# A change to a kernel

A Trainium2 kernel in raw Bass for eight cores. Each change is traced through the code before it is run; then its result is given, and at the end why.

## The inputs

From the reference program:

~~~python
D_MODEL = 1024
BATCH = 8
SEQ = 2048
DEPTH = 4
DEC_BATCH = 128
DEC_SEQ = 1
PAST_LEN = 16384
W_A = D_MODEL
W_B = D_MODEL
W_C = 2 * D_MODEL
POOL_WINDOWS = (2, 4, 8, 16)
POOL_GROUPS = 4
POOL_GW = W_A // POOL_GROUPS
POOL_CTX = 15
SGU_GROUPS = 4
SGU_GW = W_B // SGU_GROUPS
CHUNK = 128
CONV_WIDTH = 3
CONV_CTX = CONV_WIDTH - 1
N_MEM = 256
XA_HEADS = 4
XA_HD = D_MODEL // XA_HEADS
EPS = 1e-6
def setup_inputs(seed: int = 0) -> dict:
    key = jax.random.key(seed)
    ks = jax.random.split(key, 26)
    n_even = (DEPTH + 1) // 2
    n_odd = DEPTH // 2
    def nrm(k, shape, scale=1.0):
        return jax.random.normal(k, shape, jnp.float32) * scale
    return {
        "x_prompt": nrm(ks[0], (BATCH, SEQ, D_MODEL)),
        "x_sample": nrm(ks[1], (DEC_BATCH, DEC_SEQ, D_MODEL)),
        "mem_prompt": nrm(ks[2], (BATCH, N_MEM, D_MODEL)),
        "state_pool": nrm(ks[3], (n_even, DEC_BATCH, POOL_CTX, W_A)),
        "state_conv": nrm(ks[4], (n_odd, DEC_BATCH, CONV_CTX, W_C)),
        "cache_mem_k": nrm(ks[5], (DEPTH, DEC_BATCH, N_MEM, XA_HEADS, XA_HD)),
        "cache_mem_v": nrm(ks[6], (DEPTH, DEC_BATCH, N_MEM, XA_HEADS, XA_HD)),
        "norm_mix_g": 1.0 + nrm(ks[7], (DEPTH, D_MODEL), 0.05),
        "norm_xattn_g": 1.0 + nrm(ks[8], (DEPTH, D_MODEL), 0.05),
        "norm_mem_g": 1.0 + nrm(ks[9], (DEPTH, D_MODEL), 0.05),
        "w_in_ab": nrm(ks[10], (n_even, D_MODEL, 2 * W_A + 3 * W_B), D_MODEL ** -0.5),
        "pool_maps": nrm(ks[11], (n_even, POOL_GROUPS, POOL_GW, POOL_GW), POOL_GW ** -0.5),
        "pool_scale": 0.5 + nrm(ks[12], (n_even, W_A), 0.05),
        "sgu_w": nrm(ks[13], (n_even, SGU_GROUPS, CHUNK, CHUNK), CHUNK ** -0.5),
        "sgu_b": 1.0 + nrm(ks[14], (n_even, SGU_GROUPS, CHUNK), 0.1),
        "sgu_g": 1.0 + nrm(ks[15], (n_even, W_B), 0.05),
        "w_out_ab": nrm(ks[16], (n_even, W_A + W_B, D_MODEL), (W_A + W_B) ** -0.5),
        "w_in_c": nrm(ks[17], (n_odd, D_MODEL, 4 * W_C), D_MODEL ** -0.5),
        "conv_w": nrm(ks[18], (n_odd, CONV_WIDTH, W_C), CONV_WIDTH ** -0.5),
        "w_out_c": nrm(ks[19], (n_odd, W_C, D_MODEL), W_C ** -0.5),
        "w_q": nrm(ks[20], (DEPTH, D_MODEL, D_MODEL), D_MODEL ** -0.5),
        "w_k": nrm(ks[21], (DEPTH, D_MODEL, D_MODEL), D_MODEL ** -0.5),
        "w_v": nrm(ks[22], (DEPTH, D_MODEL, D_MODEL), D_MODEL ** -0.5),
        "w_o": nrm(ks[23], (DEPTH, D_MODEL, D_MODEL), D_MODEL ** -0.5),
        "norm_final_g": 1.0 + nrm(ks[24], (D_MODEL,), 0.05),
    }
~~~

## The kernel

This version passes the check below. Parts that the changes do not touch are left out, as marked.

~~~python
from contextlib import ExitStack
import numpy as np
import concourse.bass as bass
import concourse.mybir as mybir
from concourse.bass_utils import run_bass_kernel_spmd
F32 = mybir.dt.float32
BF16 = mybir.dt.bfloat16
I32 = mybir.dt.int32
AF = mybir.ActivationFunctionType
ALU = mybir.AluOpType
AX = mybir.AxisListType
NCORES = 8
D = 1024
SEQ = 2048
NS = 16
NT = SEQ + NS
DEPTH = 4
EPS = 1e-6
BLK = [(0, 512), (512, 512), (1024, 512), (1536, 256), (1792, 256 + NS)]
LEN = [512, 512, 512, 256, 256]
MIX = [0, 4, 1, 2, 3]
POOL_W = (2, 4, 8, 16)
NW = 8
NC = 4
HALO = 16
class Tally:
    def __init__(self):
        self.value = {}
        self.table = {}
        self.bank = {}
        self.sem = None
    def begin(self, sem):
        self.value = {}
        self.sem = sem
    def sig(self, name, *key):
        self.value[name] = self.value.get(name, 0) + 1
        self.table[key] = (name, self.value[name])
        return (self.sem[name] if self.sem else None), 1
    def dma(self, name, *key):
        self.value[name] = self.value.get(name, 0) + 16
        self.table[key] = (name, self.value[name])
        return (self.sem[name] if self.sem else None), 16
    def note(self, name, *key):
        self.table[key] = (name, self.value.get(name, 0))
    def at(self, *key):
        if self.sem is None:
            return None, 0
        name, value = self.table[key]
        return self.sem[name], value
class Waiter:
    def __init__(self, eng):
        self.eng = eng
        self.seen = {}
    def wait_ge(self, sem, value):
        if sem is None or self.seen.get(id(sem), 0) >= value:
            return
        self.seen[id(sem)] = value
        self.eng.wait_ge(sem, value)
class Dry:
    def then_inc(self, sem, n):
        return self
    def wait_ge(self, sem, value):
        return self
    def op(self, *args, **kw):
        return self
    matmul = transpose = activation = dma_start = memset = affine_select = iota = op
    tensor_copy = tensor_tensor = tensor_scalar = scalar_tensor_tensor = tensor_reduce = reciprocal = op
def build_program():
    nc = bass.Bass("TRN2", target_bir_lowering=False)
    def din(name, shape):
        return nc.dram_tensor(name, list(shape), F32, kind="ExternalInput").ap()
    def dout(name, shape):
        return nc.dram_tensor(name, list(shape), F32, kind="ExternalOutput").ap()
# ... lines 74 to 88 left out
    mn_d = nc.dram_tensor("mn", [DEPTH, 128, 2048], BF16, kind="Internal").ap()
    with ExitStack() as st:
        def sb(name, shape, dt):
            return st.enter_context(nc.sbuf_tensor(name, list(shape), dt))
        XP = sb("XP", [128, 8, NT], F32)
        H = sb("H", [128, 8, NT], BF16)
        YA = sb("YA", [128, 8, NT], BF16)
        WB = sb("WB", [128, NW, 2048], BF16)
        SCR = sb("SCR", [128, 4096], F32)
        SQ = sb("SQ", [128, 2, 1024], BF16)
        KV = sb("KV", [128, 4096], BF16)
        PADS = sb("PADS", [128, 4096], BF16)
        RS = sb("RS", [128, 2, 512], F32)
        GV = sb("GV", [128, 216], F32)
        onesb = sb("onesb", [128, 128], BF16)
        ident = sb("ident", [128, 128], BF16)
        INVT = sb("INVT", [128, 4, 16], F32)
        EO = sb("EO", [128, 800], F32)
        SE = sb("SE", [128, 256], F32)
        SPB = sb("SPB", [128, 256], BF16)
        VST = sb("VST", [128, 2], F32)
        NM = sb("NM", [128, 2, 4], F32)
        SM = sb("SM", [128, 2, 4], F32)
        RC = sb("RC", [128, 2, 4], F32)
        SN = sb("SN", [128, 3], F32)
        HD = sb("HD", [128, 2, 16], F32)
        PS2 = sb("PS2", [128, 2, NS], F32)
        WSC = sb("WSC", [16, 4], F32)
        EPSC = sb("EPSC", [128, 1], F32)
        PSA = st.enter_context(nc.psum_tensor("PSA", [128, 8, 512], F32))
        EOb = EO[:].bitcast(BF16)
        WT = EOb[:, 0:512].rearrange("p (g t) -> p g t", g=4)
        DG = EOb[0:16, 512:576].rearrange("p (g t) -> p g t", g=4)
        XO = EO[:, 288:544].rearrange("p (c x) -> p c x", c=8)
        CSUM = EO[:, 544:672].rearrange("p (c s) -> p c s", c=8)
        SCX = EO[:, 0:512].rearrange("p (c r s) -> p c r s", c=16, r=2)
        CO = EO[:, 512:800].rearrange("p (c x) -> p c x", c=16)
        SCb = SCR[:].bitcast(BF16)
        VN = SCb[:, 0:2048].rearrange("p (a c) -> p a c", a=2)
        JK = SCb[:, 2048:3072].rearrange("p (a c) -> p a c", a=2)
        GVT = SCR[:, 1536:2560]
        BS8 = SCR[:, 2560:3584].rearrange("p (c t) -> p c t", c=8)
        WTS = SCR[:, 3584:4096].rearrange("p (g t) -> p g t", g=4)
        SG = SCb[:, 0:2048].rearrange("p (a c) -> p a c", a=4)
        XA = SCR[:, 0:2112].rearrange("p (a j c) -> p a j c", a=2, j=2)
        PT1 = SCR[:, 2112:2640]
        PT2 = SCR[:, 2640:3168]
        POOLED = SQ[:].rearrange("p a (j c) -> p a j c", j=2)
        CG = SCR[:, 0:1024].rearrange("p (a c) -> p a c", a=2)
        CX = SCR[:, 1024:2052].rearrange("p (a c) -> p a c", a=2)
        CV = SCR[:, 2052:3076].rearrange("p (a c) -> p a c", a=2)
        KT = KV[:, 0:2048].rearrange("p (d m) -> p d m", d=8)
        VM = KV[:, 2048:4096].rearrange("p (a c) -> p a c", a=2)
        SPOOL = KV[:].bitcast(F32)[:, 0:1920].rearrange("p (c s r) -> p c s r", c=8, s=NS)
        QPAD = PADS[:, 0:2048].rearrange("p (c x) -> p c x", c=8)
        PPAD = PADS[:, 2048:4096].rearrange("p (c x) -> p c x", c=8)
        MNT = PADS[:, 2048:4096].rearrange("p (k m) -> p k m", k=8)
        MEM = PADS[:].bitcast(F32).rearrange("p (k m) -> p k m", k=8)
        MNS = SQ[:].rearrange("p a c -> p (a c)").rearrange("p (k m) -> p k m", k=8)
        NSV = SQ[:].rearrange("p a c -> p (a c)").bitcast(F32)[0:16, :]
        YAf = YA[:].rearrange("p a b -> p (a b)")
        QT = YAf[:, 0:4096].rearrange("p (d c) -> p d c", d=8)
        PT = YAf[:, 4096:8192].rearrange("p (d c) -> p d c", d=8)
        PTOK = YAf[:, 8192:12288].rearrange("p (t c) -> p t c", t=4)
        E32 = YAf[:, 12288:16384].bitcast(F32).rearrange("p (a c) -> p a c", a=2)
        def gcol(c):
            return GV[:, c:c + 1]
        def cols(b):
            t0, n = BLK[b]
            return slice(t0, t0 + n)
        def bankb(b):
            return PSA[:, b, :].bitcast(BF16)
        def cache_unit(k):
            return SCb[:, (k % NC) * 2048:(k % NC) * 2048 + 2048]
        def tiles(b):
            return [(BLK[b][0] + k * 128) // 128 for k in range(LEN[b] // 128)]
        def block_of(ti):
            return ti // 4 if ti < 12 else (3 if ti < 14 else 4)
        def stage_before(n):
            if n % 2:
                return ("ya out" if (n // 2) % 2 == 0 else "c1 out"), n // 2
            return "o out", n // 2 - 1
        def gain_base(n):
            return 112 if n == 2 * DEPTH else (32 if n % 2 else 0) + (n // 2) * 8
        FIRST = {1: (1, 0), 2: (1, 1), 4: (2, 0), 5: (2, 1), 7: (3, 0), 8: (3, 1), 10: (4, 0), 11: (4, 1),
                 13: ("mem", 0), 14: ("mem", 1)}
        T = Tally()
        T.rs = {}
        def pe_program(pe):
# ... lines 178 to 180 left out
            nw = [0]
            pend = []
            count = [0]
            def open_bank(b):
                if b in free:
                    q.wait_ge(*T.at(*free[b]))
            def next_bank(*key):
                b = ring[0]
                ring[0] = (b + 1) % 6
                T.bank[key] = b
                open_bank(b)
                return b
            def next_pair(*key):
                b = ring[0] + ring[0] % 2
                b = 0 if b == 6 else b
                ring[0] = (b + 2) % 6
                T.bank[key] = b
                open_bank(b)
                open_bank(b + 1)
                return b
            def weights(nk=8, ncol=256):
                n = nw[0]
                nw[0] += 1
                return n, WB[:, n % NW, 0:nk * ncol].rearrange("p (a b) -> p a b", a=nk)
            def loaded(w):
                q.wait_ge(*T.at("weights", w[0]))
                return w[1]
            def release(w):
                T.note("pe_done", "weights read", w[0])
            def norm_pair(n, b, p):
                width = 256 if n == "mem" else BLK[b][1]
                q.wait_ge(*T.at("square", n, b, p))
                if p == 0:
                    open_bank(7)
                for c in range(2):
                    mm = pe.matmul(PSA[:, 7, 0:width], lhsT=onesb[:], rhs=SQ[:, p % 2, c * width:(c + 1) * width],
                                   start=(p == 0 and c == 0), stop=(p == 3 and c == 1))
                mm.then_inc(*T.sig("pe_done", "norm sum", n, b, p))
                free[7] = ("norm ln", n, b)
            def step():
                count[0] += 1
                while pend and pend[0][0] + 3 <= count[0]:
                    norm_pair(*pend.pop(0)[1])
            def flush():
                while pend:
                    norm_pair(*pend.pop(0)[1])
            def group(key, w, c0, src, b, by, nk=8):
                n = BLK[b][1]
                wv = loaded(w)
                k = next_bank(*key)
                for kc in range(nk):
                    mm = pe.matmul(PSA[:, k, 0:n], lhsT=wv[:, kc, c0:c0 + 128], rhs=src[:, kc], start=(kc == 0), stop=(kc == nk - 1))
                mm.then_inc(*T.sig("pe_done", *key))
                free[k] = by
                step()
            def h_block(b):
                return H[:, :, cols(b)]
            def ya_block(b):
                return YA[:, :, cols(b)]
            def out_proj(tag, i, ready):
                for pr in range(4):
                    w = weights()
                    for jj in range(2):
                        fc = pr * 2 + jj
                        for b in range(5):
                            q.wait_ge(*T.at(*ready(b)))
                            group((tag, i, fc, b), w, jj * 128, ya_block(b), b, ("res", tag, i, fc, b))
                    release(w)
            def out_feature(tag, i, n, w, src, fc, b):
                group((tag, i, fc, b), w[fc // 2], (fc % 2) * 128, src, b, ("res", tag, i, fc, b))
                if fc % 2:
                    pend.append((count[0], (n, b, fc // 2)))
            def out_proj_blocks(tag, i, n, ready):
                w = [weights() for _ in range(4)]
                for b in MIX:
                    q.wait_ge(*T.at(*ready(b)))
                    for fc in range(8):
                        out_feature(tag, i, n, w, ya_block(b), fc, b)
                for u in w:
                    release(u)
            def mem_kv(i, pr):
                q.wait_ge(*T.at("mem norm loaded", i))
                w = weights()
                wv = loaded(w)
                k = next_bank("kv", i, 0, pr)
                for jj in range(2):
                    for kc in range(8):
                        mm = pe.matmul(PSA[:, k, jj * 256:(jj + 1) * 256], lhsT=wv[:, kc, jj * 128:(jj + 1) * 128], rhs=MNT[:, kc, :],
                                       start=(kc == 0), stop=(kc == 7))
                mm.then_inc(*T.sig("pe_done", "kv", i, 0, pr))
                free[k] = ("kv out", i, 0, pr)
                release(w)
                w = weights()
                wv = loaded(w)
                k = next_bank("kv", i, 1, pr)
                for mt in range(2):
                    for kc in range(8):
                        mm = pe.matmul(PSA[:, k, mt * 256:(mt + 1) * 256], lhsT=MNT[:, kc, mt * 128:(mt + 1) * 128], rhs=wv[:, kc, :],
                                       start=(kc == 0), stop=(kc == 7))
                mm.then_inc(*T.sig("pe_done", "kv", i, 1, pr))
                free[k] = ("kv out", i, 1, pr)
                release(w)
            def v_proj(i, ti, w):
                t0, m = ti * 128, (128 if ti < 16 else NS)
                q.wait_ge(*T.at("h", 2 * i, block_of(ti)))
                k = next_pair("v", i, ti)
                for qd in range(4):
                    wv = loaded(w[qd])
                    for kc in range(8):
                        mm = pe.matmul(PSA[0:m, k + qd // 2, (qd % 2) * 256:(qd % 2) * 256 + 256], lhsT=H[:, kc, t0:t0 + m],
                                       rhs=wv[:, kc, :], start=(kc == 0), stop=(kc == 7))
                mm.then_inc(*T.sig("pe_done", "v", i, ti))
                free[k] = free[k + 1] = ("v normed", i, ti)
# ... lines 294 to 307 left out
            def even_layer(i):
# ... lines 309 to 312 left out
                for ti in range(17):
                    v_proj(i, ti, w)
                    if i == 0 and ti in FIRST:
                        what, half = FIRST[ti]
                        for p in (2 * half, 2 * half + 1):
# ... lines 318 to 321 left out
                for u in w:
                    release(u)
                v_mix(i, 16)
                for pr in range(4):
                    wg, wu = weights(), weights()
                    for jj in range(2):
                        cc = pr * 2 + jj
                        for b in range(5):
                            group(("gb", i, cc, b), wg, jj * 128, h_block(b), b, ("gb silu", i, cc, b))
                            group(("u", i, cc, b), wu, jj * 128, h_block(b), b, ("yb", i, cc, b))
                    release(wg)
                    release(wu)
                out_proj("yb out", i, lambda b: ("yb", i, 7, b))
                def ya_map(g, b, wm):
                    q.wait_ge(*T.at("pooled", i, g, b))
                    for jj in range(2):
                        cc = g * 2 + jj
                        group(("map", i, cc, b), wm, jj * 128, POOLED[:, b % 2, :, 0:BLK[b][1]], b, ("ya", i, cc, b), nk=2)
                for g in range(4):
                    wx, wga, wm = weights(), weights(), weights(2, 256)
                    for b in range(5):
                        for jj in range(2):
                            group(("xa", i, g * 2 + jj, b), wx, jj * 128, h_block(b), b, ("xa copy", i, g * 2 + jj, b))
                        for jj in range(2):
                            group(("ga", i, g * 2 + jj, b), wga, jj * 128, h_block(b), b, ("ga silu", i, g * 2 + jj, b))
                        if b:
                            ya_map(g, b - 1, wm)
                    release(wx)
                    release(wga)
                    mem_kv(i, g)
                    ya_map(g, 4, wm)
                    release(wm)
                out_proj_blocks("ya out", i, 2 * i + 1, lambda b: ("ya", i, 7, b))
            def odd_layer(i):
                for half in range(2):
                    for pr in range(4):
                        w = [weights() for _ in range(4)]
                        for jj in range(2):
                            fc = half * 8 + pr * 2 + jj
                            for b in range(5):
                                q.wait_ge(*T.at("h", 2 * i, b))
                                group(("cg", i, fc, b), w[0], jj * 128, h_block(b), b, ("cg copy", i, fc, b))
                                group(("xc", i, fc, b), w[1], jj * 128, h_block(b), b, ("cx", i, fc, b))
                                group(("bg", i, fc, b), w[2], jj * 128, h_block(b), b, ("bg mult", i, fc, b))
                                group(("g", i, fc, b), w[3], jj * 128, h_block(b), b, ("g silu", i, fc, b))
                        for u in w:
                            release(u)
                        if half:
                            mem_kv(i, pr)
                    if half == 0:
                        out_proj("c0 out", i, lambda b: ("yc", i, 7, b))
                    else:
                        out_proj_blocks("c1 out", i, 2 * i + 1, lambda b: ("yc", i, 15, b))
            def q_proj(i, dc, b, w):
                q.wait_ge(*T.at("h", 2 * i + 1, b))
                group(("q", i, dc, b), w[dc // 2], (dc % 2) * 128, h_block(b), b, ("q copy", i, dc, b))
            def scores(i, ti):
                b = block_of(ti)
                c0 = ti * 128 - BLK[b][0]
                q.wait_ge(*T.at("q copy", i, 7, b))
                q.wait_ge(*T.at("kt", i, 3))
                k = next_pair("scores", i, ti)
                for h in range(4):
                    for dcc in range(2):
                        mm = pe.matmul(PSA[:, k + h // 2, (h % 2) * 256:(h % 2) * 256 + 256], lhsT=QT[:, 2 * h + dcc, c0:c0 + 128],
                                       rhs=KT[:, 2 * h + dcc, :], start=(dcc == 0), stop=(dcc == 1))
                mm.then_inc(*T.sig("pe_done", "scores", i, ti))
                free[k] = free[k + 1] = ("exp", i, ti)
            def p_transpose(i, ti):
                b = block_of(ti)
                tl = ti - BLK[b][0] // 128
                q.wait_ge(*T.at("p act", i, ti))
                q.wait_ge(*T.at("p dve", i, ti))
                k = next_bank("p transpose", i, ti)
                for j in range(8):
                    mm = pe.transpose(out=bankb(k)[:, j * 128:(j + 1) * 128], in_=PTOK[:, tl, j * 128:(j + 1) * 128], identity=ident[:])
                mm.then_inc(*T.sig("pe_done", "p transpose", i, ti))
                free[k] = ("pt", i, ti)
            def pv(i, dc, b):
                q.wait_ge(*T.at("pt", i, tiles(b)[-1]))
                q.wait_ge(*T.at("vm", i, 3))
                k = next_bank("pv", i, dc, b)
                for mt in range(2):
                    mm = pe.matmul(PSA[:, k, 0:LEN[b]], lhsT=VM[:, mt, dc * 128:(dc + 1) * 128], rhs=PT[:, 2 * (dc // 2) + mt, 0:LEN[b]],
                                   start=(mt == 0), stop=(mt == 1))
                mm.then_inc(*T.sig("pe_done", "pv", i, dc, b))
                free[k] = ("o", i, dc, b)
            def cache(i, k):
# ... lines 410 to 416 left out
                for c in range(2):
                    for h in range(4):
                        if k < NS:
                            mm = pe.matmul(PSA[32 * h:32 * h + 16, 6, 0:256], lhsT=QPAD[:, 2 * h + c, s * 16:(s + 1) * 16],
                                           rhs=cu[:, (2 * h + c) * 256:(2 * h + c + 1) * 256],
                                           start=(s == 0 and c == 0), stop=(s == NS - 1 and c == 1))
                        else:
                            mm = pe.matmul(PSA[32 * h:32 * h + 16, 6, 256:512], lhsT=PPAD[:, 2 * h + c, s * 16:(s + 1) * 16],
                                           rhs=cu[:, c * 1024 + h * 256:c * 1024 + (h + 1) * 256],
                                           start=(s == 0 and c == 0), stop=(s == NS - 1 and c == 1))
                mm.then_inc(*T.sig("pe_done", "cache read", i, k))
                free[6] = ("so", i)
            def sample_transpose(i, what):
                q.wait_ge(*T.at(what, i))
                k = next_bank(what + " transpose", i)
                for c in range(2):
                    mm = pe.transpose(out=bankb(k)[:, c * 128:(c + 1) * 128], in_=SPB[:, c * 128:(c + 1) * 128], identity=ident[:])
                mm.then_inc(*T.sig("pe_done", what + " transpose", i))
                free[k] = (("p pad", i) if what == "sp" else ("so back", i))
            def attention(i):
# ... lines 437 to 454 left out
                for b in range(4):
                    for dc in range(8):
                        if b < 3:
                            q_proj(i, dc, b + 1, wq)
                        if dc < len(tiles(b)):
                            p_transpose(i, tiles(b)[dc])
                        if b < 3 and dc % 2:
                            cache(i, k)
                            k += 1
                    if b == 2:
                        for u in wq:
                            release(u)
                    if b == 3:
                        flush()
# ... lines 469 to 477 left out
                    for fc in range(8):
                        if b < 3 and fc % 2 == 0 and fc // 2 < len(tiles(b + 1)):
                            scores(i, tiles(b + 1)[fc // 2])
                        if fc == 0:
                            q.wait_ge(*T.at("o", i, 6, b))
                            q.wait_ge(*T.at("o", i, 7, b))
                        out_feature("o out", i, n, wo, h_block(b), fc, b)
                        if (b in (0, 2) and fc % 2) or (b == 3 and fc < 6):
                            cache(i, k)
                            k += 1
                        if b == 1 and fc == 5:
                            sample_transpose(i, "sp")
                sample_transpose(i, "so")
# ... lines 491 to 493 left out
                for u in wo:
                    release(u)
            q.wait_ge(*T.at("constants"))
            for i in range(DEPTH):
# ... lines 498 to 503 left out
        def act_program(act):
            q = Waiter(act)
            sq_free = {}
            rs_free = {}
            nrs = [0]
            def evict(out, key, src, func, done, scale=1.0):
                q.wait_ge(*T.at(*key))
                act.activation(out=out, in_=src, func=func, scale=scale).then_inc(*T.sig("act_done", *done))
            def square(n, b, p):
                if n == "mem":
                    width, src = 256, MEM[:, 2 * p:2 * p + 2, :]
                    q.wait_ge(*T.at("mem loaded"))
                else:
                    width, src = BLK[b][1], XP[:, 2 * p:2 * p + 2, cols(b)]
                    if n:
                        tag, i = stage_before(n)
                        q.wait_ge(*T.at("res", tag, i, 2 * p + 1, b))
                    else:
                        q.wait_ge(*T.at("x loaded", b))
                if p % 2 in sq_free:
                    q.wait_ge(*T.at(*sq_free[p % 2]))
                act.activation(out=SQ[:, p % 2, 0:2 * width].rearrange("p (a c) -> p a c", a=2), in_=src, func=AF.Square).then_inc(
                    *T.sig("act_done", "square", n, b, p))
                sq_free[p % 2] = ("norm sum", n, b, p)
            def norm_rs(n, b):
                width = 256 if n == "mem" else BLK[b][1]
                r = nrs[0] % 2
                nrs[0] += 1
                T.rs[n, b] = r
                q.wait_ge(*T.at("norm sum", n, b, 3))
                if r in rs_free:
                    q.wait_ge(*T.at(*rs_free[r]))
                act.activation(out=RS[:, r, 0:width], in_=PSA[:, 7, 0:width], func=AF.Ln, bias=EPSC[:, 0:1], scale=1.0 / D).then_inc(
# ... lines 537 to 541 left out
            def out_proj_norms(n):
                for j, b in enumerate(MIX):
                    square(n, b, 0)
                    square(n, b, 1)
                    square(n, b, 2)
                    square(n, b, 3)
                    if j < 4:
                        norm_rs(n, b)
            def mem_kv(i, pr):
                for which in range(2):
                    k = T.bank.get(("kv", i, which, pr), 0)
                    if pr:
                        q.wait_ge(*T.at("kv stored", i, which, pr - 1))
                        q.wait_ge(*T.at("vm" if which else "kt", i, pr - 1))
                    elif i == 0:
                        q.wait_ge(*T.at("mem norm", DEPTH - 1))
                    evict(RS[:, which, :], ("kv", i, which, pr), PSA[:, k, :], AF.Copy, ("kv out", i, which, pr))
                    rs_free[which] = ("kv stored", i, which, pr)
            def even_layer(i):
# ... lines 561 to 566 left out
                for ti in range(17):
# ... lines 568 to 581 left out
                    act.activation(out=vst, in_=vst, func=AF.Exp, scale=-0.5).then_inc(*T.sig("act_done", "v rs", i, ti))
                    if i and ti == 0:
                        norm_rs(2 * i, 4)
                    if i == 0 and ti in FIRST:
                        what, half = FIRST[ti]
                        n, b = ("mem", 0) if what == "mem" else (0, what)
# ... lines 588 to 623 left out
            def odd_layer(i):
                cw0 = 120 + (i // 2) * 48
                for fc in range(16):
                    for b in range(5):
                        n, e = BLK[b][1], fc * 5 + b
                        k = T.bank.get(("cg", i, fc, b), 0)
                        if e >= 2:
                            q.wait_ge(*T.at("cx", i, (e - 2) // 5, (e - 2) % 5))
                        evict(CG[:, e % 2, 0:n], ("cg", i, fc, b), PSA[:, k, 0:n], AF.Copy, ("cg copy", i, fc, b))
                        if e == 0:
                            norm_rs(2 * i, 4)
                        if e >= 2:
                            q.wait_ge(*T.at("yc", i, (e - 2) // 5, (e - 2) % 5))
                        q.wait_ge(*T.at("conv halo", i, fc, b))
                        evict(CV[:, e % 2, 0:LEN[b]], ("cx", i, fc, b), CX[:, e % 2, 0:LEN[b]], AF.Copy, ("conv 0", i, fc, b),
                              scale=gcol(cw0 + fc))
                        k = T.bank.get(("g", i, fc, b), 0)
                        evict(YA[:, fc % 8, cols(b)], ("g", i, fc, b), PSA[:, k, 0:n], AF.Silu, ("g silu", i, fc, b))
                    if fc >= 8 and fc % 2:
                        mem_kv(i, (fc - 8) // 2)
                out_proj_norms(2 * i + 1)
            def q_copy(i, dc, b):
                k = T.bank.get(("q", i, dc, b), 0)
                n = BLK[b][1]
                evict(QT[:, dc, 0:n], ("q", i, dc, b), PSA[:, k, 0:n], AF.Copy, ("q copy", i, dc, b), scale=0.0625)
            def exp(i, ti):
                par, tl = ti % 2, ti - BLK[block_of(ti)][0] // 128
                k = T.bank.get(("scores", i, ti), 0)
                q.wait_ge(*T.at("max", i, ti))
                for h in range(4):
                    act.activation(out=E32[:, par, h * 256:(h + 1) * 256], in_=PSA[:, k + h // 2, (h % 2) * 256:(h % 2) * 256 + 256],
                                   func=AF.Exp, bias=NM[:, par, h:h + 1], accum_out=SM[:, par, h:h + 1]).then_inc(
                        *T.sig("act_done", "exp", i, ti))
            def p_norm(i, ti):
                par, tl = ti % 2, ti - BLK[block_of(ti)][0] // 128
                q.wait_ge(*T.at("sum inverse", i, ti))
                for h in (2, 3):
                    act.activation(out=PTOK[:, tl, h * 256:(h + 1) * 256], in_=E32[:, par, h * 256:(h + 1) * 256], func=AF.Copy,
                                   scale=RC[:, par, h:h + 1]).then_inc(*T.sig("act_done", "p act", i, ti))
            def o_copy(i, dc, b):
                k = T.bank.get(("pv", i, dc, b), 0)
                t0 = BLK[b][0]
                evict(H[:, dc, t0:t0 + LEN[b]], ("pv", i, dc, b), PSA[:, k, 0:LEN[b]], AF.Copy, ("o", i, dc, b))
            def attention(i):
# ... lines 668 to 682 left out
                for b in range(4):
                    if b < 3:
                        for dc in range(8):
                            q_copy(i, dc, b + 1)
                            if dc == 2 and b:
                                norm_rs(n, b - 1)
                    else:
# ... lines 690 to 692 left out
                    for tl in range(4):
                        if b < 3 and tl < len(tiles(b + 1)):
                            exp(i, tiles(b + 1)[tl])
                            p_norm(i, tiles(b + 1)[tl])
                        if b == 1 and tl == 0:
                            q.wait_ge(*T.at("s max", i))
                            act.activation(out=SE[:], in_=PSA[:, 6, 0:256], func=AF.Exp, bias=SN[:, 0:1], accum_out=SN[:, 1:2]).then_inc(
# ... lines 700 to 715 left out
        def dve_program(dve):
            q = Waiter(dve)
            last_body = []
            def h_chunk(n, b, kc):
                if kc == 0:
                    q.wait_ge(*T.at("norm rs", n, b))
                out = XP[:, kc, cols(b)] if n == 2 * DEPTH else H[:, kc, cols(b)]
                dve.scalar_tensor_tensor(out=out, in0=XP[:, kc, cols(b)], scalar=gcol(gain_base(n) + kc),
                                         in1=RS[:, T.rs.get((n, b), 0), 0:BLK[b][1]], op0=ALU.mult, op1=ALU.mult).then_inc(
                    *T.sig("dve_done", "h", n, b))
            def h_all(n, b):
                for kc in range(8):
                    h_chunk(n, b, kc)
            def residual(tag, i, fc, b):
                k = T.bank.get((tag, i, fc, b), 0)
                q.wait_ge(*T.at(tag, i, fc, b))
                dve.tensor_tensor(out=XP[:, fc, cols(b)], in0=PSA[:, k, 0:BLK[b][1]], in1=XP[:, fc, cols(b)], op=ALU.add).then_inc(
                    *T.sig("dve_done", "res", tag, i, fc, b))
            def out_proj(tag, i):
                for fc in range(8):
                    for b in range(5):
                        residual(tag, i, fc, b)
            def out_proj_blocks(tag, i, n):
                for j, b in enumerate(MIX):
                    for fc in range(8):
                        residual(tag, i, fc, b)
                        if j and 3 <= fc < 7:
                            h_chunk(n, MIX[j - 1], 2 * (fc - 3))
                            h_chunk(n, MIX[j - 1], 2 * (fc - 3) + 1)
            def mem_kv(i, pr):
                for which, name in enumerate(("kt", "vm")):
                    q.wait_ge(*T.at("kv out", i, which, pr))
                    out = VM[:, :, pr * 256:(pr + 1) * 256] if which else KT[:, 2 * pr:2 * pr + 2, :]
                    dve.tensor_copy(out=out, in_=RS[:, which, :].rearrange("p (a c) -> p a c", a=2)).then_inc(
                        *T.sig("dve_done", name, i, pr))
            def mem_norm(l):
                if l == 0:
                    q.wait_ge(*T.at("norm rs", "mem", 0))
                    q.wait_ge(*T.at("nsv stored", 0))
                else:
                    q.wait_ge(*T.at("mem norm stored", l - 1))
                for kc in range(8):
                    dve.scalar_tensor_tensor(out=MNS[:, kc, :], in0=MEM[:, kc, :], scalar=gcol(64 + l * 8 + kc),
                                             in1=RS[:, T.rs.get(("mem", 0), 0), 0:256], op0=ALU.mult, op1=ALU.mult).then_inc(
                        *T.sig("dve_done", "mem norm", l))
# ... lines 761 to 776 left out
            def v_bias(i, ti):
                k = T.bank.get(("v mix", i, ti), 0)
                q.wait_ge(*T.at("v mix", i, ti))
                m = 128 if ti < 16 else NS
                mix = PSA[:, k:k + 2, :].rearrange("p a (c t) -> p (a c) t", c=4)
                if ti < 16:
                    op = dve.tensor_tensor(out=YA[:, :, ti * 128:(ti + 1) * 128], in0=mix, in1=BS8, op=ALU.add)
                else:
                    for cc in range(8):
                        op = dve.tensor_scalar(out=YA[:, cc, SEQ:NT], in0=mix[:, cc, 0:NS], scalar1=BS8[:, cc, 0:1], scalar2=None,
                                               op0=ALU.add)
                op.then_inc(*T.sig("dve_done", "v bias", i, ti))
            def pool(i, g, b):
# ... lines 790 to 795 left out
                for jj in range(2):
                    cc = g * 2 + jj
                    q.wait_ge(*T.at("xa copy", i, cc, b))
                    if jj == 0:
                        if e >= 2:
                            q.wait_ge(*T.at("map", i, ((e - 2) // 5) * 2 + 1, (e - 2) % 5))
                        else:
                            q.wait_ge(*T.at("nsv stored", i))
# ... lines 804 to 807 left out
                    cur, sh, lo = x[:, jj, :], 1, 0
                    while sh < w:
                        nxt = PT2 if sh in (2, 8) else PT1
                        lo += sh
# ... lines 812 to 837 left out
                else:
                    T.note("dve_done", "pooled", i, g, b)
                    dve.tensor_copy(out=XA[:, 1 - par, :, 0:HALO], in_=x[:, :, n:n + HALO]).then_inc(*T.sig("dve_done", "halo", i, g, b))
                    q.wait_ge(*T.at("halo", i, g, b))
            def ya(i, g, b):
                for jj in range(2):
                    cc = g * 2 + jj
                    k = T.bank.get(("map", i, cc, b), 0)
                    q.wait_ge(*T.at("map", i, cc, b))
                    q.wait_ge(*T.at("ga silu", i, cc, b))
                    dve.scalar_tensor_tensor(out=YA[:, cc, cols(b)], in0=PSA[:, k, 0:BLK[b][1]], scalar=gcol(96 + (i // 2) * 8 + cc),
                                             in1=YA[:, cc, cols(b)], op0=ALU.mult, op1=ALU.mult).then_inc(
                        *T.sig("dve_done", "ya", i, cc, b))
            def even_layer(i):
                if i == 0:
                    h_all(0, 0)
                q.wait_ge(*T.at("sgu_w0 loaded", i))
                for g in range(4):
                    dve.tensor_scalar(out=DG[:, g, :], in0=ident[0:16, 0:16], scalar1=WSC[:, g:g + 1], scalar2=None,
                                      op0=ALU.mult).then_inc(*T.sig("dve_done", "sgu diag", i))
                for ti in range(17):
                    v_norm(i, ti)
                    if i == 0 and ti in FIRST and FIRST[ti][1] and FIRST[ti][0] != "mem":
                        h_all(0, FIRST[ti][0])
                    if i and ti == 0:
                        h_all(2 * i, 4)
                    if ti:
# ... lines 865 to 870 left out
                for cc in range(8):
                    for b in range(5):
                        n = BLK[b][1]
                        sg = SG[:, (cc * 5 + b) % 4, 0:n]
                        k = T.bank.get(("u", i, cc, b), 0)
                        q.wait_ge(*T.at("v bias", i, 16))
                        q.wait_ge(*T.at("gb silu", i, cc, b))
                        dve.tensor_tensor(out=sg, in0=sg, in1=YA[:, cc, cols(b)], op=ALU.mult).then_inc(
                            *T.sig("dve_done", "gate", i, cc, b))
                        q.wait_ge(*T.at("gate", i, cc, b))
                        q.wait_ge(*T.at("u", i, cc, b))
                        dve.tensor_tensor(out=YA[:, cc, cols(b)], in0=PSA[:, k, 0:n], in1=sg, op=ALU.mult).then_inc(
                            *T.sig("dve_done", "yb", i, cc, b))
                    if i == 0 and cc % 2 == 0:
                        mem_norm(cc // 2)
                out_proj("yb out", i)
                for g in range(4):
                    for b in range(5):
                        pool(i, g, b)
                        if b:
                            ya(i, g, b - 1)
                    mem_kv(i, g)
                    ya(i, g, 4)
                T.note("dve_done", "scratch read", i)
                out_proj_blocks("ya out", i, 2 * i + 1)
            def conv(i, fc, b):
                cw = 120 + (i // 2) * 48 + fc
                n, e = BLK[b][1], fc * 5 + b
                par, m = e % 2, LEN[b]
                cx, cv = CX[:, par, :], CV[:, par, :]
                if b == 0:
                    dve.memset(cx[:, 0:2], 0.0).then_inc(*T.sig("dve_done", "conv halo", i, fc, 0))
                    q.wait_ge(*T.at("conv halo", i, fc, 0))
                q.wait_ge(*T.at("cg copy", i, fc, b))
                q.wait_ge(*T.at("xc", i, fc, b))
                if e >= 2:
                    q.wait_ge(*T.at("conv 0", i, (e - 2) // 5, (e - 2) % 5))
                k = T.bank.get(("xc", i, fc, b), 0)
                dve.tensor_tensor(out=cx[:, 2:2 + n], in0=PSA[:, k, 0:n], in1=CG[:, par, 0:n], op=ALU.mult).then_inc(
                    *T.sig("dve_done", "cx", i, fc, b))
                q.wait_ge(*T.at("cx", i, fc, b))
                if b < 4:
                    if e >= 1:
                        q.wait_ge(*T.at("conv 0", i, (e - 1) // 5, (e - 1) % 5))
                    dve.tensor_copy(out=CX[:, 1 - par, 0:2], in_=cx[:, m:m + 2]).then_inc(*T.sig("dve_done", "conv halo", i, fc, b + 1))
                    q.wait_ge(*T.at("conv halo", i, fc, b + 1))
                else:
                    dve.tensor_copy(out=CO[:, fc, :], in_=cx[:, m:m + 18]).then_inc(*T.sig("dve_done", "conv rows", i, fc))
                    dve.tensor_scalar(out=cv[:, m:n], in0=SCX[:, fc, 0, :], scalar1=gcol(cw), scalar2=None, op0=ALU.mult).then_inc(
                        *T.sig("dve_done", "conv s", i, fc, 0))
                    q.wait_ge(*T.at("conv s", i, fc, 0))
                    dve.scalar_tensor_tensor(out=cv[:, m:n], in0=SCX[:, fc, 1, :], scalar=gcol(cw + 16), in1=cv[:, m:n], op0=ALU.mult,
                                             op1=ALU.add).then_inc(*T.sig("dve_done", "conv s", i, fc, 1))
                    q.wait_ge(*T.at("conv s", i, fc, 1))
                    dve.scalar_tensor_tensor(out=cv[:, m:n], in0=cx[:, 2 + m:2 + n], scalar=gcol(cw + 32), in1=cv[:, m:n], op0=ALU.mult,
                                             op1=ALU.add).then_inc(*T.sig("dve_done", "conv s", i, fc, 2))
                q.wait_ge(*T.at("conv 0", i, fc, b))
                for r in (1, 2):
                    dve.scalar_tensor_tensor(out=cv[:, 0:m], in0=cx[:, r:r + m], scalar=gcol(cw + 16 * r), in1=cv[:, 0:m], op0=ALU.mult,
                                             op1=ALU.add).then_inc(*T.sig("dve_done", "conv", i, fc, b, r))
                    q.wait_ge(*T.at("conv", i, fc, b, r))
                k = T.bank.get(("bg", i, fc, b), 0)
                q.wait_ge(*T.at("bg", i, fc, b))
                dve.tensor_tensor(out=cv[:, 0:n], in0=PSA[:, k, 0:n], in1=cv[:, 0:n], op=ALU.mult).then_inc(
                    *T.sig("dve_done", "bg mult", i, fc, b))
                q.wait_ge(*T.at("bg mult", i, fc, b))
                q.wait_ge(*T.at("g silu", i, fc, b))
                dve.tensor_tensor(out=YA[:, fc % 8, cols(b)], in0=YA[:, fc % 8, cols(b)], in1=cv[:, 0:n], op=ALU.mult).then_inc(
                    *T.sig("dve_done", "yc", i, fc, b))
            def odd_layer(i):
                q.wait_ge(*T.at("sconv loaded", i))
                for half in range(2):
                    for f8 in range(8):
                        for b in range(5):
                            if half == 0 and f8 == 0 and b == 0:
                                h_all(2 * i, 4)
                            conv(i, half * 8 + f8, b)
                        if half and f8 % 2:
                            mem_kv(i, f8 // 2)
                    if half == 0:
                        out_proj("c0 out", i)
                T.note("dve_done", "scratch read", i)
                out_proj_blocks("c1 out", i, 2 * i + 1)
            def row_max(i, ti):
                par = ti % 2
                k = T.bank.get(("scores", i, ti), 0)
                q.wait_ge(*T.at("scores", i, ti))
                dve.tensor_reduce(out=NM[:, par, :], in_=PSA[:, k:k + 2, :].rearrange("p a (h m) -> p (a h) m", h=2), axis=AX.X, op=ALU.max,
                                  negate=True).then_inc(*T.sig("dve_done", "max", i, ti))
            def p_norm(i, ti):
                par, tl = ti % 2, ti - BLK[block_of(ti)][0] // 128
                q.wait_ge(*T.at("exp", i, ti))
                dve.reciprocal(out=RC[:, par, :], in_=SM[:, par, :]).then_inc(*T.sig("dve_done", "sum inverse", i, ti))
                q.wait_ge(*T.at("sum inverse", i, ti))
                for h in range(2):
                    dve.tensor_scalar(out=PTOK[:, tl, h * 256:(h + 1) * 256], in0=E32[:, par, h * 256:(h + 1) * 256],
                                      scalar1=RC[:, par, h:h + 1], scalar2=None, op0=ALU.mult).then_inc(
                        *T.sig("dve_done", "p dve", i, ti))
            def pt_copy(i, ti):
                b = block_of(ti)
                c0 = ti * 128 - BLK[b][0]
                k = T.bank.get(("p transpose", i, ti), 0)
                q.wait_ge(*T.at("p transpose", i, ti))
                dve.tensor_copy(out=PT[:, :, c0:c0 + 128], in_=bankb(k).rearrange("p (d t) -> p d t", d=8)).then_inc(
                    *T.sig("dve_done", "pt", i, ti))
            def o_copy(i, dc, b):
                k = T.bank.get(("pv", i, dc, b), 0)
                t0 = BLK[b][0]
                q.wait_ge(*T.at("pv", i, dc, b))
                dve.tensor_copy(out=H[:, dc, t0:t0 + LEN[b]], in_=PSA[:, k, 0:LEN[b]]).then_inc(*T.sig("dve_done", "o", i, dc, b))
            def attention(i):
# ... lines 982 to 996 left out
                for b in range(4):
# ... lines 998 to 1003 left out
                    for tl in range(4):
# ... lines 1005 to 1012 left out
                        if b == 1 and tl == 1:
                            q.wait_ge(*T.at("s exp", i))
                            dve.reciprocal(out=SN[:, 2:3], in_=SN[:, 1:2]).then_inc(*T.sig("dve_done", "s inverse", i))
                            q.wait_ge(*T.at("s inverse", i))
                            dve.tensor_scalar(out=SPB[:], in0=SE[:], scalar1=SN[:, 2:3], scalar2=None, op0=ALU.mult).then_inc(
                                *T.sig("dve_done", "sp", i))
                        residual("o out", i, 2 * tl, b)
# ... lines 1020 to 1039 left out
            for g, w in enumerate(POOL_W):
                dve.tensor_scalar(out=INVT[:, g, :], in0=HD[:, 0, :], scalar1=float(w), scalar2=None, op0=ALU.min).then_inc(
                    *T.sig("dve_done", "counts", g))
            q.wait_ge(*T.at("counts", 3))
# ... lines 1044 to 1086 left out
        MIXER_UNITS = [4 + 8 + 4 + 20 + 4, 16 + 4 + 24 + 4]
        def pool_program(pool):
            q = Waiter(pool)
            units = weight_units()
            nw = [0]
            def load(count):
                for _ in range(count):
                    n = nw[0]
                    nw[0] += 1
                    src, size = next(units)
                    if n >= NW:
                        q.wait_ge(*T.at("weights read", n - NW))
                    pool.dma_start(out=WB[:, n % NW, 0:size], in_=src).then_inc(*T.dma("w%d" % (n % NW), "weights", n))
            def cache(i, k):
                if k >= NC:
                    q.wait_ge(*T.at("cache read", i, k - NC))
                src = ck_d[i, k] if k < NS else cv_d[i, k - NS]
                pool.dma_start(out=cache_unit(k), in_=src).then_inc(*T.dma("c%d" % (k % NC), "cache", i, k))
# ... lines 1105 to 1133 left out
            def move(sem, key, out, in_):
                sp.dma_start(out=out, in_=in_).then_inc(*T.dma(sem, *key))
            def even_loads(i):
                j = i // 2
                if i:
                    q.wait_ge(*T.at("cache read", i - 1, 2 * NS - 1))
                move("sgu_w_in", ("sgu_w loaded", i), WTS, sgu_w_d[j])
                move("sgu_in", ("sgu rows loaded", i), GVT, sgu_g_d[j].partition_broadcast(128))
                move("sgu_in", ("sgu rows loaded", i), SCR[:, 2560:3584], sgu_b_d[j].partition_broadcast(128))
                move("wsc_in", ("sgu_w0 loaded", i), WSC[:], sgu_w0_d[j].partition_broadcast(16))
            def spool_load(i):
                j = i // 2
                if i:
                    q.wait_ge(*T.at("pv", i - 1, 7, 3))
                move("spool_in", ("spool loaded", i), SPOOL, spool_f[j])
                move("state_out", ("history stored", i), nps_h[j], spool_d[j][:, 1:15, :])
            def mem_norm_load(i):
                if i:
                    q.wait_ge(*T.at("cache read", i - 1, 2 * NS - 1))
                else:
                    q.wait_ge(*T.at("mem norm", DEPTH - 1))
                q.wait_ge(*T.at("mem norm stored", DEPTH - 1))
                move("mn_in", ("mem norm loaded", i), PADS[:, 2048:4096], mn_d[i])
            def kv_stores(i):
                for pr in range(4):
                    for which in range(2):
                        q.wait_ge(*T.at("kv out", i, which, pr))
                        out = nmv_d[i, pr] if which else nmk_d[i][:, 2 * pr:2 * pr + 2, :]
                        move("kv_out%d" % which, ("kv stored", i, which, pr), out, RS[:, which, :].rearrange("p (a c) -> p a c", a=2))
            def x_load(b):
                move("x_in%d" % b, ("x loaded", b), XP[:, :, cols(b)], x_d[:, :, cols(b)])
# ... lines 1165 to 1209 left out
        T.begin({name: st.enter_context(nc.semaphore(name)) for name in sorted(T.value)})
        block = st.enter_context(nc.Block())
        @block.tensor
        def _(eng):
            pe_program(eng)
        @block.scalar
        def _(eng):
            act_program(eng)
        @block.vector
        def _(eng):
            dve_program(eng)
        @block.gpsimd
        def _(eng):
            pool_program(eng)
        @block.sync
        def _(eng):
            sp_program(eng)
    return nc
_CACHE = {}
def kernel(**inputs):
# ... lines 1230 to 1234 left out
    def units(w):
        *lead, r, c = w.shape
        t = w.reshape(*lead, 8, 128, c // 256, 256)
        k = len(lead)
        return f(t.transpose(*range(k), k + 2, k + 1, k, k + 3)).reshape(*lead, c // 256, 128, 2048)
    def chunks(g):
        return g.reshape(-1, 128).T
# ... lines 1242 to 1268 left out
    R = res.results
    def tokens(r, lead):
        k = r.ndim - 3
        return f(r.transpose(*range(k), k + 2, k + 1, k)).reshape(*r.shape[:k], r.shape[k + 2], -1)
# ... lines 1273 to 1284 left out
~~~

## The check

Each version is built for the chip and then run in the instruction-level simulator with its race detector on. The run must end, and the outputs must be finite and agree with the reference within bounds. A version can fail by a data race, a semaphore race, a deadlock, NaN or inf, wrong values, a read of memory that it has not written, or a refusal by the build. The simulator fills memory that was never written with NaN and refuses most reads of bytes that still belong to an earlier tile.

## Change 1, to the kernel above

~~~diff
--- before.py
+++ after.py
@@ -219,7 +219,7 @@
                 free[7] = ("norm ln", n, b)
             def step():
                 count[0] += 1
-                while pend and pend[0][0] + 3 <= count[0]:
+                while pend and pend[0][0] + (3 if BLK[pend[0][1][1]][1] == 512 else 5) <= count[0]:
                     norm_pair(*pend.pop(0)[1])
             def flush():
                 while pend:
@@ -250,12 +250,14 @@
                 group((tag, i, fc, b), w[fc // 2], (fc % 2) * 128, src, b, ("res", tag, i, fc, b))
                 if fc % 2:
                     pend.append((count[0], (n, b, fc // 2)))
-            def out_proj_blocks(tag, i, n, ready):
+            def out_proj_blocks(tag, i, n, ready, between=None):
                 w = [weights() for _ in range(4)]
                 for b in MIX:
                     q.wait_ge(*T.at(*ready(b)))
                     for fc in range(8):
                         out_feature(tag, i, n, w, ya_block(b), fc, b)
+                        if between and b == 0 and fc == 3:
+                            between()
                 for u in w:
                     release(u)
             def mem_kv(i, pr):
@@ -349,9 +351,13 @@
                     release(wx)
                     release(wga)
                     mem_kv(i, g)
-                    ya_map(g, 4, wm)
+                    if g < 3:
+                        ya_map(g, 4, wm)
+                        release(wm)
+                def last_map():
+                    ya_map(3, 4, wm)
                     release(wm)
-                out_proj_blocks("ya out", i, 2 * i + 1, lambda b: ("ya", i, 7, b))
+                out_proj_blocks("ya out", i, 2 * i + 1, lambda b: ("ya", i, 7, b), last_map)
             def odd_layer(i):
                 for half in range(2):
                     for pr in range(4):
@@ -735,10 +741,12 @@
                 for fc in range(8):
                     for b in range(5):
                         residual(tag, i, fc, b)
-            def out_proj_blocks(tag, i, n):
+            def out_proj_blocks(tag, i, n, between=None):
                 for j, b in enumerate(MIX):
                     for fc in range(8):
                         residual(tag, i, fc, b)
+                        if between and b == 0 and fc == 3:
+                            between()
                         if j and 3 <= fc < 7:
                             h_chunk(n, MIX[j - 1], 2 * (fc - 3))
                             h_chunk(n, MIX[j - 1], 2 * (fc - 3) + 1)
@@ -890,9 +898,10 @@
                         if b:
                             ya(i, g, b - 1)
                     mem_kv(i, g)
-                    ya(i, g, 4)
+                    if g < 3:
+                        ya(i, g, 4)
                 T.note("dve_done", "scratch read", i)
-                out_proj_blocks("ya out", i, 2 * i + 1)
+                out_proj_blocks("ya out", i, 2 * i + 1, lambda: ya(i, 3, 4))
             def conv(i, fc, b):
                 cw = 120 + (i // 2) * 48 + fc
                 n, e = BLK[b][1], fc * 5 + b
~~~

### Trace

1. Hunks in order.
   - `step()`: the delay before a pending `norm_pair` becomes 5 groups when the block width is not 512 (blocks 3 and 4). Touches PSUM bank 7 and `SQ`.
   - PE `out_proj_blocks`: a `between` callback after `fc == 3` of block 0.
   - PE `even_layer`: the last `ya_map(3, 4, wm)` and its `release(wm)` move into `last_map`. Touches `POOLED`, ring banks and `wm`.
   - DVE `out_proj_blocks`: the same callback place.
   - DVE `even_layer`: `ya(i, 3, 4)` moves into it, after the `"scratch read"` note. Touches `YA` columns of block 4.

2. The delay, as a type question. `pend[0][1][1]` is the `b` in `(n, b, fc // 2)`. Only `out_feature` appends, with b an integer, so `BLK[...]` indexes legally. Lambda and default arguments are consistent: odd layers pass no `between`.

3. Can the delay of 5 stall `out_proj_blocks`? Block 4 comes second in `MIX`. Its p=3 is appended after fc=7 at count c and becomes due at c+5, the step after fc=4 of block 1. DVE stops at `h_chunk` after residual fc=3 of block 1, waiting for "norm rs" of block 4. PE's fc=4 needs the ring bank used six groups earlier, which is fc=6 of block 4, already freed by its residual. So PE reaches the norm pair. Block 1's p=0 is also due at c+5. It waits for `square(n,1,0)`, which ACT runs after `norm_rs(n,4)`; that waits for the pair just issued, and for res fc=1 of block 1, already given. No cycle here.

4. The same delay entering `odd_layer`. Block 4 of "o out" leaves pairs pending. If the left-out end of attention does not flush them, p=1 is due after the first odd group, p=2 after the third and p=3 after the fifth ("cg" of b=1). The fifth group's bank was last used by fc=6 of block 4, so it opens. ACT's `norm_rs(2*i, 4)` at e == 0 waits for that pair, and PE needs no ACT result later than `square(n,4,3)`. It closes.

5. The delay at the end of attention. Block 3's p=1 was due after fc=6 and is now due after block 4's first group, which lies past `sample_transpose(i, "so")`. Whether ACT's `square(n,3,3)` precedes the producer of "so" is in left-out lines; this stays open and does not count.

6. The move on PE: count the ring. Block 0 fc 0..3 take four banks, map 6 and map 7 the next two, and fc=4 comes back to the bank of fc=0, freed by residual 0. DVE runs residuals 0..3, then `ya(i,3,4)`, then residuals 4..7, the same order. Map bank keys are freed by ("ya", i, cc, 4), which is signalled there. PE's block 4 opens with a wait on ("ya", i, 7, 4), after the callback, so it reads finished `YA` columns.

7. The move and `wm`. `release(wm)` now notes a later `pe_done` value, after the four `weights()` of the out projection have been taken. Those four plus `wx, wga, wm` and the two units of `mem_kv(i, 3)` are nine units on `NW` = 8 slots. In order the group takes `wx`=n, `wga`=n+1, `wm`=n+2, kv=n+3 and n+4, out=n+5..n+8. Unit n+8 reuses slot n, which is `wx`, released before `mem_kv`. Slot n+2 is next wanted by unit n+10, beyond the four, and `release(wm)` comes at fc=3 of block 0. The `ya` callback reads PSUM, `GV` and `YA` only, so the earlier "scratch read" note covers no `SCR` read that it misses.

8. The move and the source of the map. `ya_map` reads `rhs=POOLED[:, b % 2, :, 0:BLK[b][1]]`. With b=4 that is index 0, 272 columns for each j. And `POOLED = SQ[:].rearrange("p a (j c) -> p a j c", j=2)`, so these bytes are `SQ[:, 0, 0:272]` and `SQ[:, 0, 512:784]`. Who writes `SQ[:, 0]` next? ACT's `out_proj_norms(2*i+1)` begins with `square(n, 0, 0)`, writing `SQ[:, p % 2, 0:2 * width]` = `SQ[:, 0, 0:1024]`. Every byte of the map's source is covered.

9. What orders that square after the map? Its waits are ("res", "ya out", i, 1, 0), and `sq_free[0]`, the last "norm sum" of an earlier norm. Before the change, PE issued map (3,4) ahead of block 0's fc=1; the sum for fc=1 completes after the map because, per the Trainium skill's TensorE page, matmuls start and complete in program order. The residual of fc=1 therefore implied the map had read its source. Now fc=1 precedes the map on PE, and residual 1 on DVE says nothing about it. That closure is gone.

10. Run it with counts. Let fc=1 of block 0 end at count c; p=0 is appended with c. fc=2 gives c+1, fc=3 gives c+2. Then `last_map`: map cc=6 is issued and its `step()` makes c+3. Block 0 is 512 wide, so the limit is 3 and `norm_pair(n, 0, 0)` runs there, before map cc=7. It waits for ("square", n, 0, 0). Thus the matmuls of map cc=7 always come after ACT has replaced `POOLED[:, 0]` with squares of `XP`: the stale-source error for cc=7 is certain. The matmuls of map cc=6 read the same bytes with nothing between them and the ACT write: PE may run fc=2, fc=3 and map 6 while ACT's square, released by residual 1, writes.

11. Could a hidden ACT wait order the square after map (7,4)? Part of ACT `even_layer` is left out, but `out_proj_norms` and `square` are printed whole. Such a wait would turn step 10 into a cycle, since PE waits for the square before issuing map 7. The printed waits hold nothing of that kind. The page on the overall architecture says engines run in parallel and synchronize only through semaphores, so the pair stays unordered.

12. Remaining reach: `square(n, 0, 1)` writes slot 1 after res 3; slot 1 was last read by map (3,3), issued before block 0, which is safe. All of this occurs in both even layers, first in layer 0.

13. Weighing. The unordered pair of ACT's `square(2*i+1, 0, 0)` writing `SQ[:, 0]` and PE's map cc=6 reading it as `POOLED[:, 0]` exists on every schedule and is met at that write in layer 0, with the race detector on. Wrong values in the ya columns of block 4 (cc=7 surely) would follow only once outputs are compared. A deadlock would need unseen waits. The forecast is a data race.

Verdict before the run: it fails with a data race (chance of passing: 3 in 100).

### Result

The version failed with a data race.

~~~text
RaceCondition: Single-core race (core 0)
WRITE(SQ) without proper synchronization with prior op READ(SQ) which is PE instruction #2565, but this WRITE is only synchronized with PE instructions through #2548.
Prior Instruction I-2974 :  PE Matmult out=[dt.float32@PSA_set:[[4096, 128], [1, 272]]] in=[dt.bfloat16@SQ_set:[[2048, 128], [1, 272]], dt.bfloat16@WB_set+2048:[[16384, 128], [1, 128]]] start_tensor_calc=True stop_tensor_calc=False tile_size=(128, 128) tile_position=(0, 0) 
Current Instruction I-20638 : ACT Activation out=[dt.bfloat16@SQ_set:[[2048, 128], [1, 1024]]] in=[dt.float32@XP_set:[[16512, 128], [2064, 2], [1, 512]], 0, 1, 0] func=ActivationFunctionType.Square  update:S[act_done]++1
~~~

## Trying a fix

Steps 8 to 10 found this fault. The message's ACT write of 1024 `SQ` columns is `square(n, 0, 0)`; PE #2565 reads 272 columns, a block 4 map, beyond the known #2548. A repair must put both maps before fc=1, whose residual releases that square.

~~~diff
--- before.py
+++ after.py
@@ -257,5 +257,5 @@
                     for fc in range(8):
                         out_feature(tag, i, n, w, ya_block(b), fc, b)
-                        if between and b == 0 and fc == 3:
+                        if between and b == 0 and fc == 0:
                             between()
                 for u in w:
@@ -746,5 +746,5 @@
                     for fc in range(8):
                         residual(tag, i, fc, b)
-                        if between and b == 0 and fc == 3:
+                        if between and b == 0 and fc == 0:
                             between()
                         if j and 3 <= fc < 7:
~~~

PE issues fc=0, map 6, map 7, then fc=1, so residual 1 again proves that both maps have read `POOLED`. DVE takes the banks in the same order, and p=0 is appended only after the maps. The remaining risk is the delay of 5: at the end of attention block 3's p=1 falls past the "so" transpose, and left-out ACT lines may make that a deadlock. A pass is more likely than not. Chance of passing: 73 in 100.

The patched version deadlocked.

~~~text
DeadlockException: Deadlock detected!
simulate(): machine quiescent with 5 timeline(s) still parked — deadlock:
  Core 0: PE waits for ACT, ACT waits for PE.
  Core 0: PE is stuck at I-4735 (EventSemaphore, just before kernel.py:439): act_done (Sem100) is 423 and must be >= 425. ACT I-21011 (Activation, kernel.py:531) would add 1, but comes 1 instruction after I-21010, where ACT is stuck; 1338 more instructions would add to it.
  Core 0: ACT is stuck at I-21010 (EventSemaphore, just before kernel.py:531): pe_done (Sem113) is 556 and must be >= 559. PE I-4738 (Matmult, kernel.py:439) would add 1, but comes 3 instructions after I-4735, where PE is stuck; 1831 more instructions would add to it.
[cut]
~~~

### A second try, on top of the first

The race is gone; the deadlock that it hid is the cycle left open in step 5. With the change's lines added, `kernel.py:439` is the transpose in `sample_transpose` and `kernel.py:531` the activation in `square`. PE wants `act_done` 425, likely the "so" result, and has 423. ACT wants `pe_done` 559 and has 556. The transpose makes 557, block 4's fc=0 makes 558, and `norm_pair(n, 3, 1)` makes 559, so ACT is stopped before `square(n, 3, 3)`. The `else 5` in `step()` did this: p=1, appended after fc=3, waits five groups, but only four remain in block 3. A repair must issue it by fc=7. A limit of 4 does so, and keeps a longer delay for both narrow blocks. The message's end is cut.

~~~diff
--- before.py
+++ after.py
@@ -220,5 +220,5 @@
             def step():
                 count[0] += 1
-                while pend and pend[0][0] + (3 if BLK[pend[0][1][1]][1] == 512 else 5) <= count[0]:
+                while pend and pend[0][0] + (3 if BLK[pend[0][1][1]][1] == 512 else 4) <= count[0]:
                     norm_pair(*pend.pop(0)[1])
             def flush():
~~~

With 4, p=0 is issued at fc=5 and p=1 at fc=7, before the "so" transpose, so `square(n, 3, 3)` can run. By the end of an eight-group block the same two pairs have been issued as with the old limit of 3. Pairs carried into the next phase come one group later, well within the six ring banks. Left-out waits there are the remaining risk, and a small one. Chance of passing: 91 in 100.

The patched version passed the check.

The patch cures both faults, though it was not run on a chip. The maps now follow one group of block 0 instead of four, and the longer delay shrinks from 5 to 4. The first try ran the moved maps without the limit of 4 and deadlocked; the limit of 4 was not run without the moved maps. "A repair must put both maps before fc=1" is too strong: a wait on the last map in `square`, with the norm pair kept behind the map, could also order them. "A repair must issue it by fc=7" is too strict as well: with ACT's order and the two `SQ` slots as they are, the pair has to be issued ahead of the "so" transpose, and a place between fc=7 and that transpose would do. The 558 and 559 rest on left-out lines, and so does the reading of 425 as the "so" result, placed on ACT just after `square(n, 3, 3)`.

## Why change 1 failed

A write to `SQ` needs a semaphore that covers the earlier PE read; the rule comes from the first message and the code. The kernel before the change was protected because DVE waited for the map in `ya(i, 3, 4)` before any residual of "ya out".

The second rule comes from the second message and the code: PE may not wait for an ACT result that lies behind a square whose slot only a later PE norm sum frees. The old limit of 3 issued block 3's p=1 at fc=6, ahead of the "so" transpose.

A chip is harmed too: in the failing order PE waits for the square before issuing map cc=7, which then reads squares (from the code; not run).

The trace in hindsight. Steps 8 to 10 decided the race: the alias of `POOLED` and `SQ`, the lost order behind residual 1, and the count that places `norm_pair(n, 0, 0)` between map cc=6 and map cc=7. Step 5 found the place of the second fault and left it open; the second run shows the deadlock there, which the race had hidden. Step 2's "Only `out_feature` appends" and step 4 lean on left-out lines, and no message tests them alone. Step 11's doubt about a hidden ACT wait is settled: the first message shows none reaching #2565. The overwritten source of map cc=7 is absent from the patched version, where both maps come before fc=1.

To carry over. When a reader of an aliased buffer is moved later on its queue, find the next writer of the same bytes and check that what it waits for still comes after the moved read. Then count whether that queue waits for the writer before the read is issued. When an issue is delayed by a count, find the first wait on another engine that it now falls behind.
